# A change to a kernel

A Trainium2 kernel in raw Bass. Each change is traced through the code before it is run; then its result is given, and at the end why.

## The inputs

From the reference program:

~~~python
D_MODEL = 1024
BATCH = 1
SEQ = 256
DEPTH = 2
ATT_HEADS = 8
ATT_HEAD_DIM = 64
ATT_V_DIM = 2 * ATT_HEAD_DIM
ROPE_DIM = ATT_HEAD_DIM // 4
ROPE_THETA = 500000.0
Q_BLOCK = 128
SSM_INNER = 2 * D_MODEL
SSM_HEAD_DIM = 64
SSM_HEADS = SSM_INNER // SSM_HEAD_DIM
SSM_GROUPS = 8
SSM_STATE = 128
SSM_CONV = 5
SSM_CHUNK = 128
DT_MIN = 0.001
DT_MAX = 0.1
PEER_HEADS = 8
PEER_KEYS = 128
PEER_EXPERTS = PEER_KEYS * PEER_KEYS
PEER_KEY_DIM = 256
PEER_HALF = PEER_KEY_DIM // 2
PEER_TOPK = 16
PEER_BLOCK = 128
RMS_EPS = 1e-6
Q_COLS = ATT_HEADS * 2 * ATT_HEAD_DIM
K_COLS = ATT_HEADS * 2 * ATT_HEAD_DIM
V_COLS = ATT_HEADS * ATT_V_DIM
Z_COLS = SSM_INNER
XBC_COLS = SSM_INNER + 2 * SSM_GROUPS * SSM_STATE
DT_COLS = 2 * SSM_HEADS
GATE_COLS = 2 * D_MODEL
IN_COLS = Q_COLS + K_COLS + V_COLS + Z_COLS + XBC_COLS + DT_COLS + GATE_COLS
kernel_name = "hybrid_diffattn_ssd_peer_encoder"
~~~

The reference program's inputs, by name, type and shape:

~~~text
x: float32 [1, 256, 1024]
positions: int32 [1, 256]
norm1_g: float32 [2, 1024]
w_in: float32 [2, 1024, 11328]
gate_b: float32 [2, 2048]
diff_lam: float32 [2, 4, 64]
subln_g: float32 [2, 128]
w_att_br: float32 [2, 1024, 1024]
conv_w: float32 [2, 5, 4096]
conv_b: float32 [2, 4096]
dt_bias: float32 [2, 2, 32]
a_log: float32 [2, 2, 32]
d_skip: float32 [2, 32]
ssm_norm_g: float32 [2, 2048]
w_ssm_br: float32 [2, 2048, 1024]
w_out: float32 [2, 1024, 1024]
norm2_g: float32 [2, 1024]
peer_wq: float32 [2, 1024, 2048]
peer_keys: float32 [2, 8, 2, 128, 128]
peer_u: float32 [2, 16384, 1024]
peer_v: float32 [2, 16384, 1024]
final_g: float32 [1024]
~~~

## The kernel

This version passes the check below. Parts that the changes do not touch are left out, as marked.

~~~python
import math
from contextlib import ExitStack
import numpy as np
import concourse.bass as bass
from concourse import mybir
F32 = mybir.dt.float32
U32 = mybir.dt.uint32
I32 = mybir.dt.int32
ALU = mybir.AluOpType
ACT = mybir.ActivationFunctionType
AX = mybir.AxisListType
DEPTH, SEQ, DM = 2, 256, 1024
P = 128
TB = SEQ // P
KD = DM // P
HEADS, HD, VD = 8, 64, 128
ROPE = HD // 4
THETA = 500000.0
INNER, SH, SP_, GROUPS, STATE, CONV = 2048, 32, 64, 8, 128, 5
HPG = SH // GROUPS
XT = INNER // P
NXBC = (INNER + 2 * GROUPS * STATE) // P
PH, PK, TOPK = 8, 128, 16
EXPERTS = PK * PK
SLOTS = PH * TOPK
# ... lines 26 to 35 stand in the diff
    _at += _s
NPAR = _at
CONST_SIZES = [("ident", P), ("tri_le", P), ("tri_ge", P), ("ones", P), ("prot", P), ("iota", TOPK), ("freq", 1)]
CONST = {}
_at = 0
for _n, _s in CONST_SIZES:
    CONST[_n] = (_at, _at + _s)
    _at += _s
NCONST = _at
RING = 16
QUAD = 4
QUADS = RING // QUAD
WAVES = SLOTS // RING
# ... lines 49 to 51 left out
        self.sem, self.per_layer = sem, per_layer
    def at(self, layer, n):
        return layer * self.per_layer + n
# ... lines 55 to 60 left out
    def wait(self):
        self.eng.wait_ge(self.count.sem, self.count.at(self.layer, self.n))
def bc(ap, axis, n):
    shape = list(ap.shape)
    shape.insert(axis, n)
    return ap.unsqueeze(axis).broadcast_to(shape)
def encoder_kernel(nc, x, positions, consts, params, w_stream, w_dt, keys_t, norm2_rows, final_row,
                   peer_u, peer_v, out):
    with ExitStack() as ctx:
        base = [(nc.sbuf_base + 63) // 64 * 64]
        end = nc.sbuf_usable_end
        def place(at, name, shape, dt=F32):
            size = int(np.prod(shape[1:])) * 4
            assert at + size <= end, (name, at + size, end)
            return nc.alloc_sbuf_tensor_at(name, shape, dt, offset=at), (at + size + 31) // 32 * 32
# ... lines 76 to 78 left out
        x_tok = fixed("x_tok", [P, TB, DM])
        hT = fixed("hT", [P, KD, SEQ])
        w_ring = fixed("w_ring", [P, 2, 4096])
        cst = fixed("cst", [P, NCONST])
        cos_t = fixed("cos_t", [P, SEQ])
        sin_t = fixed("sin_t", [P, SEQ])
        par_all = fixed("par_all", [P, DEPTH, NPAR])
        par = fixed("par", [P, NPAR])
        wdt_all = fixed("wdt_all", [P, DEPTH, KD * 2 * SH])
# ... lines 88 to 100 left out
        def const(name):
            return cst[:, CONST[name][0]:CONST[name][1]]
        def param(name, i=0, n=None):
            a = PARAM[name][0] + i
            return par[:, a:(PARAM[name][1] if n is None else a + n)]
        ident, tri_le, tri_ge, ones = const("ident"), const("tri_le"), const("tri_ge"), const("ones")
        arena = base[0]
        at = arena
        xbc, at = place(at, "xbc", [P, NXBC, SEQ])
        qk, at = place(at, "qk", [P, 2 * HEADS, SEQ])
        x_fwd, _ = place(at - 2 * HEADS * SEQ * 4, "x_fwd", [P, TB, INNER])
        attT, _ = place(at, "attT", [P, KD, SEQ])
        x_bwd, _ = place(at, "x_bwd", [P, TB, INNER])
        v_tok, at = place(at + KD * SEQ * 4, "v_tok", [P, TB, DM])
        zT, at = place(at, "zT", [P, XT, SEQ])
        gateT, at = place(at, "gateT", [P, 2 * KD, SEQ])
        temps = at
        m_mat, at = place(at, "m_mat", [P, 2, 6, HPG, P])
        cbm, at = place(at, "cbm", [P, 2, 6, P])
        a_tri, at = place(at, "a_tri", [P, 4, HPG, P])
        y_grp, at = place(at, "y_grp", [P, 2, TB, HPG * SP_])
        dt_v, at = place(at, "dt_v", [P, TB, 2 * SH])
        a_v, at = place(at, "a_v", [P, TB, 2 * SH])
        f_col, at = place(at, "f_col", [P, TB, 2 * SH])
        off_b, at = place(at, "off_b", [P, 2 * SH])
        sp, at2 = place(temps + 16384, "sp", [P, 6, TB * 2 * SH])
        c_tmp, at2 = place(at2, "c_tmp", [P, 2, 2, SEQ])
        xn, _ = place(temps, "xn", [P, TB, DM])
        rot_tmp, at2 = place(at2, "rot_tmp", [P, 2, SEQ])
        e_buf, a3 = place(temps, "e_buf", [P, 2, 2, TB, SEQ])
        wT, a3 = place(a3, "wT", [P, 2, TB, SEQ])
        o_sq, a3 = place(temps, "o_sq", [P, TB * HEADS, VD])
        s_tmp, a3 = place(temps, "s_tmp", [P, 4, SEQ])
        y_sq2, _ = place(temps, "y_sq2", [P, 2, 2, SEQ])
        r_bc, _ = place(temps + 8192, "r_bc", [P, SEQ])
        trig, _ = place(temps, "trig", [P, 4, SEQ])
        pos_i, _ = place(temps + 8192, "pos_i", [P, SEQ], I32)
        o_view = a_tri[:].rearrange("p t r l -> p (t r l)").rearrange("p (b h e) -> p b h e", b=TB, h=HEADS)
        at = arena
        ring, at = place(at, "ring", [P, RING, DM])
# ... lines 141 to 149 stand in the diff
        best, at = place(at, "best", [P, TB, PH, TOPK])
        posn, at = place(at, "posn", [P, TB, PH, TOPK], U32)
        idxf, at = place(at, "idxf", [P, 2 * PH, TOPK])
        ab_u, at = place(at, "ab_u", [P, 2, SLOTS], U32)
        ab_f, at = place(at, "ab_f", [P, 2, SLOTS])
        selv, at = place(at, "selv", [P, 2, SLOTS])
        ex_i, at = place(at, "ex_i", [P, TB, SLOTS], U32)
# ... lines 157 to 165 stand in the diff
        def two(b):
            return bank[b][:].rearrange("p (j t) -> p j t", j=2)
        def once(name):
            return ctx.enter_context(nc.semaphore(name))
        def sem(name, per_layer):
            return Count(once(name), per_layer)
        setup_loaded = once("setup_loaded")
        chunk_loaded = [sem(f"chunk_loaded{i}", 16 * CHUNKS // 2) for i in range(2)]
        chunk_begun = sem("chunk_begun", CHUNKS)
# ... lines 175 to 180 left out
        sq_done = sem("sq_done", 2)
# ... lines 182 to 184 left out
        bank_full = sem("bank_full", FILLS)
        bank_empty = sem("bank_empty", FILLS)
# ... lines 187 to 223 left out
        y_copied = sem("y_copied", GROUPS)
        y_turned = sem("y_turned", GROUPS)
        yz_ready = sem("yz_ready", GROUPS)
        ysq_ready = sem("ysq_ready", XT // 2)
        ysq_used = sem("ysq_used", XT // 2)
        yms_ready = sem("yms_ready", 1)
        yrms_ready = sem("yrms_ready", 1)
# ... lines 231 to 240 stand in the diff
        quad_free = sem("quad_free", QUADS * WAVES_LAYER)
        gelu_done = sem("gelu_done", TB)
        wgt_ready = sem("wgt_ready", TB)
        diag_ready = sem("diag_ready", TB * 3 * QUADS * WAVES)
        diag_used = sem("diag_used", 2 + TB * 3 * QUADS * WAVES)
        dve_step = sem("dve_step", DVE_STEPS)
        out_ready = once("out_ready")
# ... lines 248 to 252 left out
        def _(sync):
# ... lines 254 to 256 left out
            sync.dma_start(pos_i[:], positions.broadcast_to([P, SEQ])).then_inc(setup_loaded, 16)
            sync.dma_start(wdt_all[:], w_dt.rearrange("l p n -> p l n")).then_inc(setup_loaded, 16)
            for s in range(2):
                sync.dma_start(w_ring[:, s, :], w_stream[s]).then_inc(chunk_loaded[s].sem, 16)
            with sync.Fori(0, DEPTH * CHUNKS // 2 - 1) as i:
                for s in range(2):
                    sync.wait_ge(chunk_begun.sem, 2 * i + s + 2)
                    sync.dma_start(w_ring[:, s, :], w_stream[bass.ds(2 * i + s + 2, 1)].rearrange("a p n -> p (a n)"))\
                        .then_inc(chunk_loaded[s].sem, 16)
            sync.wait_ge(out_ready, 1)
            sync.dma_start(out[0].rearrange("(b p) d -> p b d", p=P), h2[:]).then_inc(stored, 16)
            sync.wait_ge(stored, 16)
        @block.tensor
        def _(pe):
            def wait(sig, n, L):
                pe.wait_ge(sig.sem, sig.at(L, n))
            def wait_alone(sig, value):
                value = pe.to_reg(value)
                pe.wait_ge(setup_loaded, 80)
                pe.wait_ge(sig.sem, value)
            pe.wait_ge(setup_loaded, 80)
            with pe.Fori(0, DEPTH) as L:
                def chunk_wait(c):
                    wait(chunk_loaded[c % 2], 16 * (c // 2 + 1), L)
                def turn_normed(u):
                    wait(xn_ready, u + 1, L)
                    for j in range(4):
                        for k in (2 * j, 2 * j + 1):
                            for b in range(TB):
                                ins = pe.transpose(two(j)[:, k % 2, b * P:(b + 1) * P],
                                                   xn[:, b, k * P:(k + 1) * P], ident)
                        ins.then_inc(bank_full.sem, 1)
                def project(slot, rhs, b0, full, ks=KD, tiles=4, free=lambda j: None):
                    w = w_ring[:, slot, :].rearrange("p (k n) -> p k n", k=ks)
                    for j in range(tiles):
                        if j % 2 == 0:
                            free(j // 2)
                        for k in range(ks):
                            ins = pe.matmul(two(b0 + j // 2)[:, j % 2, :], w[:, k, j * P:(j + 1) * P],
                                            rhs(k), start=(k == 0), stop=(k == ks - 1))
                            if j == 0 and k == 0:
                                ins.then_inc(chunk_begun.sem, 1)
                        if j % 2 == 1:
                            ins.then_inc(full.sem, 1)
                def half(c, u, m):
                    if u == 0:
                        chunk_wait(c)
                    wait(bank_empty, m - 1, L)
                    w = w_ring[:, c % 2, :].rearrange("p (k n) -> p k n", k=KD)
                    for j in (2 * u, 2 * u + 1):
                        for k in range(KD):
                            ins = pe.matmul(two(m % 2)[:, j % 2, :], w[:, k, j * P:(j + 1) * P], hT[:, k, :],
                                            start=(k == 0), stop=(k == KD - 1))
                            if j == 0 and k == 0:
                                ins.then_inc(chunk_begun.sem, 1)
                    ins.then_inc(bank_full.sem, 1)
                turn_normed(0)
                wait_alone(bank_empty, bank_empty.at(L, 4))
                with pe.Fori(0, 2) as i:
                    for s in range(2):
                        pe.wait_ge(chunk_loaded[s].sem, chunk_loaded[s].at(L, 16 * (i + 1)))
                        w = w_ring[:, s, :].rearrange("p (k n) -> p k n", k=KD)
                        for j in range(4):
                            m = 2 * s + j // 2
                            if j % 2 == 0:
                                pe.wait_ge(bank_empty.sem, bank_empty.at(L, M_QK + 4 * i + m - 1))
                            for k in range(KD):
                                ins = pe.matmul(two(m % 2)[:, j % 2, :], w[:, k, j * P:(j + 1) * P], hT[:, k, :],
                                                start=(k == 0), stop=(k == KD - 1))
                                if j == 0 and k == 0:
                                    ins.then_inc(chunk_begun.sem, 1)
                            if j % 2 == 1:
                                ins.then_inc(bank_full.sem, 1)
                for c in range(2):
                    for i in range(4 * c, 4 * c + 4):
                        wait(bank_empty, M_QK + i + 1, L)
# ... lines 333 to 336 left out
                    chunk_wait(C_V + c)
                    w = w_ring[:, c, :].rearrange("p (k n) -> p k n", k=KD)
                    for b in range(TB):
                        m = M_V + 2 * c + b
                        wait(bank_empty, m - 1, L)
                        for k in range(KD):
                            ins = pe.matmul(bank[m % 2][:], hT[:, k, b * P:(b + 1) * P], w[:, k, :],
                                            start=(k == 0), stop=(k == KD - 1))
                            if b == 0 and k == 0:
                                ins.then_inc(chunk_begun.sem, 1)
                        ins.then_inc(bank_full.sem, 1)
# ... lines 348 to 399 left out
                for j in range(4):
# ... lines 401 to 403 left out
                    ins.then_inc(bank_full.sem, 1)
                wait(bank_empty, M_ATT + 4, L)
                wait(cums_copied, 1, L)
                for c in range(2):
                    chunk_wait(C_ATT + c)
# ... lines 409 to 450 left out
                for g in range(GROUPS):
# ... lines 452 to 455 left out
                    if g < len(beside):
                        half(beside[g], 0, M_Z + 2 + 2 * g)
# ... lines 458 to 464 left out
                    for l in range(TB):
                        terms = [(0, 0, x_fwd), (2, 0, x_bwd), (5, 1, x_bwd)] if l == 0 else \
                                [(1, 1, x_fwd), (3, 1, x_bwd), (4, 0, x_fwd)]
                        for r in range(HPG):
                            h = HPG * g + r
                            col = l * HPG * SP_ + r * SP_
                            for n, (t, s, xs) in enumerate(terms):
                                ins = pe.matmul(bank[5 + p][:, col:col + SP_], m_mat[:, p, t, r, :],
                                                xs[:, s, h * SP_:(h + 1) * SP_], start=(n == 0), stop=(n == 2))
                    ins.then_inc(y_done.sem, 1)
                    if g < len(beside):
                        half(beside[g], 1, M_Z + 3 + 2 * g)
# ... lines 477 to 479 left out
                    for j in range(2):
                        for l in range(TB):
                            ins = pe.transpose(two(7)[:, j, l * P:(l + 1) * P], y_grp[:, p, l, j * P:(j + 1) * P], ident)
                    ins.then_inc(y_turned.sem, 1)
                for i in range(XT // 2):
                    wait(ysq_ready, i + 1, L)
                    for u in range(2):
                        ins = pe.matmul(bank[4][:, 0:SEQ], ones, y_sq2[:, i % 2, u, :],
# ... lines 488 to 490 left out
                wait(bank_empty, M_GSSM + 4, L)
                for c in range(4):
                    chunk_wait(C_SSM + c)
                    project(c % 2, lambda k: zT[:, k, :], c, mix_full, ks=XT, tiles=2)
                wait(mix_empty, 8, L)
                for c in range(2):
                    chunk_wait(C_OUT + c)
                    w = w_ring[:, c, :].rearrange("p (k n) -> p k n", k=KD)
                    for b in range(TB):
                        for k in range(KD):
                            ins = pe.matmul(bank[2 * c + b][:], gateT[:, k, b * P:(b + 1) * P], w[:, k, :],
                                            start=(k == 0), stop=(k == KD - 1))
                            if b == 0 and k == 0:
# ... lines 504 to 524 stand in the diff
                        wait(bank_empty, FILLS, L)
                    for n in range(2):
                        ins = pe.matmul(bank[b0 + n][:], ident, x_tok[:, b, n * 512:(n + 1) * 512], start=True,
                                        stop=False, skip_group_check=True)
                        if b == 0:
                            ins.then_inc(diag_used.sem, 1)
                    with pe.Fori(0, WAVES) as w:
                        for q in range(QUADS):
                            pe.wait_ge(gathered[q].sem,
                                       gathered[q].at(L, 16 * QUAD * (WAVES * (2 * b + 1) + w + 1)))
                            for s in range(3):
                                pe.wait_ge(diag_ready.sem, diag_ready.at(L, 3 * (QUADS * (WAVES * b + w) + q) + s + 1))
                                for n in range(2):
                                    ins = pe.matmul(bank[b0 + n][:], diag[:, s, :],
                                                    ring[:, QUAD * q + s, n * 512:(n + 1) * 512],
# ... lines 540 to 542 left out
        def _(act):
            def wait(sig, n, L):
                act.wait_ge(sig.sem, sig.at(L, n))
            def wait_alone(sig, value):
                value = act.to_reg(value)
                act.wait_ge(setup_loaded, 80)
                act.wait_ge(sig.sem, value)
            def squares(u, L):
                for b in range(TB):
                    ins = act.activation(xn[:, b, :], x_tok[:, b, :], ACT.Square, accum_out=ssq[:, b:b + 1])
# ... lines 553 to 555 left out
            def gained(m0, gain, L):
                for j in range(4):
                    wait(bank_full, m0 + j + 1, L)
                    for k in (2 * j, 2 * j + 1):
                        ins = act.activation(hT[:, k, :], two(j)[:, k % 2, :], ACT.Copy, scale=param(gain, k, 1))
                    ins.then_inc(bank_empty.sem, 1)
# ... lines 562 to 566 left out
            with act.Fori(0, DEPTH) as L:
# ... lines 568 to 570 left out
                act.activation(aneg[:], param("alog"), ACT.Exp).then_inc(alog_exp.sem, 1)
                gained(0, "n1g", L)
                for i in range(8):
                    wait(bank_full, M_QK + i + 1, L)
                    act.activation(qk[:, 2 * i:2 * i + 2, :], two(i % 2), ACT.Copy).then_inc(bank_empty.sem, 1)
                for i in range(4):
                    c, b = divmod(i, 2)
                    wait(bank_full, M_V + i + 1, L)
                    act.activation(v_tok[:, b, c * 512:(c + 1) * 512], bank[i % 2][:], ACT.Copy).then_inc(bank_empty.sem, 1)
# ... lines 580 to 585 left out
                def exps(h):
# ... lines 587 to 590 left out
                    for c in range(2):
                        for b in range(TB):
                            ins = act.activation(e_buf[:, p, c, b, :], two(2 + c)[:, b, :], ACT.Exp,
                                                 bias=nb[:, p, c, b:b + 1], scale=HD ** -0.5,
                                                 accum_out=sums[:, p, c, b:b + 1])
                    ins.then_inc(exp_done.sem, 1)
                def raw(j):
                    wait(bank_full, M_XBC + j + 1, L)
                    act.activation(xbc[:, 2 * j:2 * j + 2, :], two(j % 2), ACT.Copy).then_inc(bank_empty.sem, 1)
# ... lines 600 to 603 left out
                for h in range(HEADS):
# ... lines 605 to 613 left out
                    act.activation(wT[:, p], two(4 + p), ACT.Copy).then_inc(wT_ready.sem, 1)
# ... lines 615 to 617 left out
                def gate(m, tile):
                    wait(bank_full, m + 1, L)
# ... lines 620 to 622 left out
                    ins.then_inc(bank_empty.sem, 1)
# ... lines 624 to 628 left out
                for j in range(4):
                    wait(bank_full, M_ATT + j + 1, L)
                    act.activation(attT[:, 2 * j:2 * j + 2, :], two(4 + j), ACT.Copy, scale=subg[:, 0:1])\
                        .then_inc(bank_empty.sem, 1)
                def aside(m):
# ... lines 634 to 637 left out
                    wait(bank_full, m + 1, L)
                    act.activation(zT[:, 2 * i:2 * i + 2, :], two(i % 2), ACT.Silu).then_inc(bank_empty.sem, 1)
                def copy_y(g):
# ... lines 641 to 643 left out
                    act.activation(y_grp[:, g % 2], bank[5 + g % 2][:].rearrange("p (l n) -> p l n", l=TB), ACT.Copy)\
# ... lines 645 to 649 left out
                def cross_exps(g, t):
# ... lines 651 to 654 left out
                    for r in range(HPG):
                        ins = act.activation(m_mat[:, g % 2, t, r, :], bank[2 + src % 2][:, r * P:(r + 1) * P], ACT.Exp,
                                             bias=off_b[:, col + r:col + r + 1])
                    ins.then_inc(offexp_done.sem, 1)
                def cross_cb(g):
# ... lines 660 to 662 left out
                    act.activation(cbm[:, g % 2, 4:6, :], bank[4][:, P:3 * P].rearrange("p (t l) -> p t l", t=2), ACT.Copy)\
                        .then_inc(cboff_copied.sem, 1)
                aside(M_Z)
                aside(M_Z + 1)
# ... lines 667 to 671 left out
                for g in range(GROUPS):
# ... lines 673 to 675 left out
                    if g < 5:
                        aside(M_Z + 2 + 2 * g)
# ... lines 678 to 682 left out
                    if g < 5:
                        aside(M_Z + 3 + 2 * g)
# ... lines 685 to 687 left out
                        wait(ysq_used, i - 1, L)
                    act.activation(y_sq2[:, i % 2], zT[:, 2 * i:2 * i + 2, :], ACT.Square).then_inc(ysq_ready.sem, 1)
                wait(yms_ready, 1, L)
                act.activation(r_bc[:], r_bc[:], ACT.Sqrt).then_inc(yrms_ready.sem, 1)
                wait(mix_empty, 12, L)
                act.dma_start(keys[:], keys_t[bass.ds(L, 1)].rearrange("a p (t k) -> p (a t) k", k=PK))\
                    .then_inc(peer_loaded.sem, 16)
                act.dma_start(g2row[:], norm2_rows[bass.ds(L, 1)].broadcast_to([P, DM])).then_inc(peer_loaded.sem, 16)
# ... lines 696 to 713 stand in the diff
                    with act.Fori(0, WAVES) as w:
                        for q in range(QUADS):
                            for s in range(3):
                                n = 3 * (QUADS * (WAVES * b + w) + q) + s
                                wait_alone(diag_used, diag_used.at(L, n + 1))
                                act.activation(diag[:, s, :], ident, ACT.Copy,
                                               scale=wgt[:, b, bass.ds(RING * w + QUAD * q + s, 1)])\
                                    .then_inc(diag_ready.sem, 1)
            wait(x_ready, 1, DEPTH)
            act.dma_start(g2row[:], final_row.broadcast_to([P, DM])).then_inc(peer_loaded.sem, 16)
            squares(0, DEPTH)
        @block.vector
        def _(dve):
            def wait(sig, n, L):
                dve.wait_ge(sig.sem, sig.at(L, n))
            def wait_alone(sig, value):
                value = dve.to_reg(value)
                dve.wait_ge(setup_loaded, 80)
                dve.wait_ge(sig.sem, value)
# ... lines 733 to 743 left out
            trig_do(dve.tensor_scalar(trig[:, 0, :], trig[:, 0, :], const("freq"), None, ALU.mult))
            for side, quarter in ((2, 0.0), (3, 0.25)):
                trig_do(dve.tensor_scalar(trig[:, 1, :], trig[:, 0, :], 1.0 / (2 * math.pi), quarter, ALU.mult, ALU.add))
                trig_do(dve.tensor_scalar(trig[:, 1, :], trig[:, 1, :], MAGIC, None, ALU.add))
                trig_do(dve.tensor_scalar(trig[:, 1, :], trig[:, 1, :], -MAGIC, None, ALU.add))
                for n, t in enumerate((T1, T2, T3)):
                    trig_do(dve.scalar_tensor_tensor(out=trig[:, side, :], in0=trig[:, 1, :], scalar=-t,
                                                     in1=trig[:, 0 if n == 0 else side, :], op0=ALU.mult, op1=ALU.add))
                if quarter:
                    trig_do(dve.tensor_scalar(trig[:, side, :], trig[:, side, :], math.pi / 2, None, ALU.add))
# ... lines 754 to 756 left out
            with dve.Fori(0, DEPTH) as L:
                st = Steps(dve, dve_step, L)
                def step(ins):
                    st.do(ins)
                    st.wait()
# ... lines 762 to 764 left out
                def normed(u):
                    wait(sq_done, u + 1, L)
                    dve.tensor_scalar(rms[:], ssq[:], 1.0 / DM, EPS, ALU.mult, ALU.add).then_inc(ms_ready.sem, 1)
# ... lines 768 to 778 left out
                dve.tensor_reduce(lam2[:], lamp[:], AX.X, ALU.add).then_inc(lam_in.sem, 1)
# ... lines 780 to 785 left out
                for i in range(HEADS):
# ... lines 787 to 792 left out
                    dve.tensor_tensor(pair, pair, rot_tmp[:], ALU.add).then_inc(rot_empty.sem, 1)
                wait(dt_proj, 1, L)
                dve.tensor_tensor(sp[:, 0, :].rearrange("p (b n) -> p b n", b=TB),
                                  bank[3][:, 0:2 * 2 * SH].rearrange("p (b n) -> p b n", b=TB),
                                  bc(param("dtb"), 1, TB), ALU.add).then_inc(dt_abs_in.sem, 1)
# ... lines 798 to 811 left out
                dve.tensor_tensor(a_v[:], dt_v[:], bc(aneg[:], 1, TB), ALU.mult).then_inc(a_ready.sem, 1)
# ... lines 813 to 822 left out
                def convolve(j):
                    wait(bank_empty, M_XBC + j + 1, L)
# ... lines 825 to 871 left out
                dve.tensor_scalar(ossq[:], ossq[:], 1.0 / VD, EPS, ALU.mult, ALU.add).then_inc(oms_ready.sem, 1)
                wait(orms_ready, 1, L)
                step(dve.reciprocal(ossq[:], ossq[:]))
                dve.tensor_tensor(o16, o16, bc(ossq[:], 2, VD), ALU.mult).then_inc(att_normed.sem, 1)
# ... lines 876 to 880 left out
                wait(bank_empty, M_ATT, L)
                for i in range(4):
                    wait(mix_full, i + 1, L)
                    g = gateT[:, 2 * i:2 * i + 2, :]
                    dve.tensor_tensor(g, two(i), g, ALU.mult).then_inc(mix_empty.sem, 1)
# ... lines 886 to 906 left out
                def decay_times_cb(g):
# ... lines 908 to 913 left out
                    for t in range(4):
                        wait(dec_exp, 4 * g + t + 1, L)
                        dve.tensor_tensor(m_mat[:, p, t], m_mat[:, p, t], bc(cbm[:, p, t, :], 1, HPG), ALU.mult)
                    wait(offexp_done, 2 * g + 2, L)
                    wait(cboff_copied, g + 1, L)
                    dve.tensor_tensor(m_mat[:, p, 4:6], m_mat[:, p, 4:6], bc(cbm[:, p, 4:6, :], 2, HPG), ALU.mult)\
                        .then_inc(m_ready.sem, 1)
                def skip_and_gate(g):
                    wait(y_turned, g + 1, L)
                    for j in range(2):
                        t = 2 * g + j
                        ins = dve.scalar_tensor_tensor(out=xbc[:, t, :], in0=xbc[:, t, :], scalar=param("dsk", t, 1),
                                                       in1=two(7)[:, j, :], op0=ALU.mult, op1=ALU.add)
                    step(ins)
                    wait(bank_empty, M_Z + g + 1, L)
# ... lines 929 to 943 left out
                for t in range(XT):
                    wait(ysq_ready, t // 2 + 1, L)
                    ins = dve.tensor_scalar(zT[:, t, :], zT[:, t, :], param("sng", t, 1), None, ALU.mult)
                ins.then_inc(m_scaled.sem, 1)
                wait(ysq_used, XT // 2, L)
                dve.tensor_scalar(r_bc[:], bank[4][:, 0:SEQ], 1.0 / INNER, EPS, ALU.mult, ALU.add)\
                    .then_inc(yms_ready.sem, 1)
                wait(yrms_ready, 1, L)
                wait(bank_empty, M_NORM2, L)
                step(dve.reciprocal(r_bc[:], r_bc[:]))
                step(dve.tensor_tensor(gateT[:, KD:2 * KD, :], gateT[:, KD:2 * KD, :], bc(r_bc[:], 1, KD), ALU.mult))
                for i in range(4):
                    wait(mix_full, 4 + i + 1, L)
                    step(dve.tensor_tensor(s_tmp[:, 0:2, :], two(i), gateT[:, KD + 2 * i:KD + 2 * i + 2, :], ALU.mult))
                    g = gateT[:, 2 * i:2 * i + 2, :]
                    dve.tensor_tensor(g, g, s_tmp[:, 0:2, :], ALU.add).then_inc(mix_empty.sem, 1)
                    wait(mix_empty, 4 + i + 1, L)
                for i in range(4):
                    c, b = divmod(i, 2)
                    wait(mix_full, 8 + i + 1, L)
                    xs = x_tok[:, b, c * 512:(c + 1) * 512]
                    dve.tensor_tensor(xs, bank[i][:], xs, ALU.add).then_inc(mix_empty.sem, 1)
                normed(1)
# ... lines 967 to 975 stand in the diff
                    for t in top:
                        ins = dve.max_index(idxs[:, b, t, 0:8], vals[:, b, t, 0:8], sc[:, b, t, :])
                    step_alone(ins)
                    for t in top:
                        ins = dve.match_replace(sc[:, b, t, :], vals[:, b, t, 0:8], sc[:, b, t, :], NEG)
                    step_alone(ins)
                    for t in top:
                        ins = dve.max(vals[:, b, t, 8:16], sc[:, b, t, :])
                    step_alone(ins)
# ... lines 985 to 1053 stand in the diff
                        ins = dve.tensor_tensor(x_tok[:, b, n * 512:(n + 1) * 512], bank[4 + 2 * b + n][:],
                                                acc_v[:, n * 512:(n + 1) * 512], ALU.add)
                    ins.then_inc(x_ready.sem, 1)
                    wait_alone(x_ready, x_ready.at(L, b + 2))
                assert st.n == DVE_STEPS, st.n
            dve.wait_ge(sq_done.sem, sq_done.at(DEPTH, 1))
            dve.tensor_scalar(rms[:], ssq[:], 1.0 / DM, EPS, ALU.mult, ALU.add).then_inc(ms_ready.sem, 1)
            dve.wait_ge(rms_ready.sem, rms_ready.at(DEPTH, 1))
            dve.reciprocal(rstd[:], rms[:]).then_inc(fin_step, 1)
            dve.wait_ge(fin_step, 1)
            dve.wait_ge(peer_loaded.sem, peer_loaded.at(DEPTH, 16))
            for b in range(TB):
                ins = dve.scalar_tensor_tensor(out=h2[:, b, :], in0=x_tok[:, b, :], scalar=rstd[:, b:b + 1], in1=g2row[:],
# ... lines 1067 to 1069 left out
        def _(pool):
            def wait(sig, n, L):
                pool.wait_ge(sig.sem, sig.at(L, n))
            def wait_alone(*waits):
                waits = [(sig, pool.to_reg(value)) for sig, value in waits]
                pool.wait_ge(setup_loaded, 80)
                for sig, value in waits:
                    pool.wait_ge(sig.sem, value)
            pool.wait_ge(setup_loaded, 80)
            with pool.Fori(0, DEPTH) as L:
                wait(a_ready, 1, L)
                wait(bank_full, M_ATT + 4, L)
                for g in range(GROUPS):
                    for t in range(4):
                        d, b = divmod(t, 2)
                        if g >= 1:
                            wait(f_done, 4 * (g - 1) + t + 1, L)
                        pool.tensor_tensor(a_tri[:, t], bc(tri_ge if d else tri_le, 1, HPG),
                                           bc(a_v[:, b, d * SH + HPG * g:d * SH + HPG * (g + 1)], 2, P), ALU.mult)\
                            .then_inc(atri_ready.sem, 1)
                def wave(b, table, w, half, opening):
                    n = WAVES * (2 * b + table) + w
                    pool.tensor_copy(stage[:, half, :], ex_i[:, b, bass.ds(RING * w, RING)]).then_inc(staged.sem, 1)
                    for q in range(QUADS):
# ... lines 1094 to 1096 left out
                        if not (opening and b == 0 and table == 0):
                            waits.append((quad_free, quad_free.at(L, QUADS * (n - 1) + q + 1)))
                        if table == 0 and b > 0:
                            waits.append((diag_used, diag_used.at(L, 2 + 3 * QUADS * WAVES * b)))
                        if table == 1 and not opening:
                            waits.append((diag_used, diag_used.at(L, 2 + 3 * (QUADS * (WAVES * b + w - 1) + q + 1))))
                        wait_alone(*waits)
                        for s in range(QUAD):
                            r = QUAD * q + s
                            pool.indirect_dma_start(ring[:, r, :], None, peer_v if table else peer_u,
# ... lines 1107 to 1120 stand in the diff
def _features(v):
    return v.reshape(DEPTH, -1, P).transpose(0, 2, 1)
def _rows(v):
    return np.broadcast_to(v.reshape(DEPTH, 1, -1), (DEPTH, P, v[0].size))
def _constants():
    c = np.zeros((P, NCONST), np.float32)
    col = {k: slice(*v) for k, v in CONST.items()}
    i = np.arange(P)
# ... lines 1129 to 1132 left out
    half = ROPE // 2
    prot = np.zeros((P, P), np.float32)
    freq = np.zeros(P, np.float32)
    for c0 in range(0, P, HD):
        for j in range(half):
            prot[c0 + half + j, c0 + j] = -1.0
            prot[c0 + j, c0 + half + j] = 1.0
            freq[c0 + j] = freq[c0 + half + j] = np.float32(THETA ** (-2.0 * j / ROPE))
    c[:, col["prot"]] = prot
    c[:, col["iota"]] = np.arange(TOPK)
    c[:, col["freq"]] = freq[:, None]
    return c
def kernel(x, positions, norm1_g, w_in, gate_b, diff_lam, subln_g, w_att_br, conv_w, conv_b, dt_bias, a_log, d_skip,
# ... lines 1146 to 1155 left out
    w_stream = np.concatenate([
        _columns(w[:, :, q0:v0], 4), _columns(w[:, :, v0:z0], 2), _columns(w[:, :, x0:d0], 8),
        _columns(w[:, :, g0:g0 + DM], 2), _columns(a["w_att_br"], 2), _columns(w[:, :, z0:x0], 4),
        _columns(w[:, :, g0 + DM:n], 2), _columns(a["w_ssm_br"], 4), _columns(a["w_out"], 2), _columns(a["peer_wq"], 4)], axis=1)
# ... lines 1160 to 1162 left out
    row0 = np.array([[l * EXPERTS] for l in range(DEPTH)], np.float32)
    params = np.concatenate([
        _features(a["norm1_g"]), _features(a["norm2_g"]), _features(a["ssm_norm_g"]), conv, _features(a["conv_b"]),
        _features(a["gate_b"]), _features(a["subln_g"]), _features(skip), _rows(a["dt_bias"]), _rows(a["a_log"]),
        _rows(a["diff_lam"]), _rows(lam_init), _rows(row0)], axis=2)
# ... lines 1168 to 1181 left out
    ins, maps = [], {}
# ... lines 1183 to 1190 left out
~~~

## The check

Each version is built for the chip and then run in the instruction-level simulator with its race detector on. The run must end, and the outputs must be finite and agree with the reference within bounds. A version can fail by a data race, a semaphore race, a deadlock, NaN or inf, wrong values, a read of memory that it has not written, or a refusal by the build. The simulator fills memory that was never written with NaN and refuses most reads of bytes that still belong to an earlier tile.

## Change 1, to the kernel above

~~~diff
--- before.py
+++ after.py
@@ -26,10 +26,14 @@
 EPS = 1e-6
 NEG = -3.0e38
 C_QK, C_V, C_XBC, C_GATT, C_ATT, C_Z, C_GSSM, C_SSM, C_OUT, C_WQ, CHUNKS = 0, 4, 6, 14, 16, 18, 22, 24, 28, 30, 34
-M_QK, M_V, M_XBC, M_GATT, M_ATT, M_Z, M_GSSM, M_NORM2, M_QRY, M_KEYS, FILLS = 4, 12, 16, 32, 36, 40, 48, 52, 56, 64, 72
+M_QK, M_V, M_XBC, M_GATT, M_ATT, M_Z, M_GSSM, M_NORM2, M_ROUTE, FILLS = 4, 12, 16, 32, 36, 40, 48, 52, 56, 72
+ROUTE_FILLS = [("q", 0), ("q", 1), ("q", 2), ("s", 0, 0), ("s", 0, 1), ("q", 3), ("q", 4), ("s", 1, 0), ("s", 1, 1),
+               ("q", 5), ("q", 6), ("s", 2, 0), ("s", 2, 1), ("q", 7), ("s", 3, 0), ("s", 3, 1)]
 PARAM_SIZES = [("n1g", KD), ("n2g", KD), ("sng", XT), ("cw", NXBC * CONV), ("cb", NXBC), ("gb", 2 * KD),
                ("sub", 1), ("dsk", XT), ("dtb", 2 * SH), ("alog", 2 * SH), ("lam", 4 * HD), ("laminit", 1), ("row0", 1)]
 PARAM = {}
+FILL = {f: M_ROUTE + i for i, f in enumerate(ROUTE_FILLS)}
+PARTS = PH // 2
 _at = 0
 for _n, _s in PARAM_SIZES:
     PARAM[_n] = (_at, _at + _s)
@@ -141,9 +145,8 @@
         sc, at = place(at, "sc", [P, TB, 2 * PH, PK])
         h2, at = place(at, "h2", [P, TB, DM])
         keys, at = place(at, "keys", [P, 2 * PH, PK])
-        qryT, _ = place(at, "qryT", [P, 2 * PH, SEQ])
-        cand, at = place(at, "cand", [P, PH, TOPK, TOPK])
-        eq, at = place(at, "eq", [P, PH, TOPK, TOPK])
+        cand, at = place(at, "cand", [P, 2, TOPK, TOPK])
+        eq, at = place(at, "eq", [P, 2, TOPK, TOPK])
         g2row, at = place(at, "g2row", [P, DM])
         vals, at = place(at, "vals", [P, TB, 2 * PH, TOPK])
         idxs, at = place(at, "idxs", [P, TB, 2 * PH, TOPK], U32)
@@ -157,9 +160,10 @@
         gsum, at = place(at, "gsum", [P, TB, PH])
         gate_w, at = place(at, "gate_w", [P, TB, PH, TOPK])
         act_u, at = place(at, "act_u", [P, TB, SLOTS])
+        stage, at = place(at, "stage", [P, 2, RING], U32)
+        qryT, _ = place(at, "qryT", [P, 2 * PH, SEQ])
         gel, at = place(at, "gel", [P, TB, SLOTS])
         wgt, at = place(at, "wgt", [P, TB, SLOTS])
-        stage, at = place(at, "stage", [P, 2, RING], U32)
         diag, at = place(at, "diag", [P, 3, P])
         acc_v, at = place(at, "acc_v", [P, DM])
         bank = [ctx.enter_context(nc.psum_tensor(f"bank{i}", [P, 512], F32)) for i in range(8)]
@@ -231,10 +235,9 @@
         m_scaled = sem("m_scaled", 1)
         peer_loaded = sem("peer_loaded", 32)
         h2_ready = sem("h2_ready", 1)
-        sc_copied = sem("sc_copied", 8)
         best_shift = sem("best_shift", TB)
         best_exp = sem("best_exp", TB)
-        experts_ready = sem("experts_ready", TB)
+        experts_ready = sem("experts_ready", TB * PARTS)
         WAVES_LAYER = 2 * TB * WAVES
         staged = sem("staged", WAVES_LAYER)
         gathered = [sem(f"gathered{q}", 16 * QUAD * WAVES_LAYER) for q in range(QUADS)]
@@ -504,21 +507,31 @@
                                 ins.then_inc(chunk_begun.sem, 1)
                         ins.then_inc(mix_full.sem, 1)
                 turn_normed(1)
-                wait(bank_empty, M_QRY, L)
-                for c in range(4):
-                    chunk_wait(C_WQ + c)
-                    m = M_QRY + 2 * c
-                    project(c % 2, lambda k: hT[:, k, :], 0, bank_full, free=lambda j: wait(bank_empty, m + j - 1, L))
-                wait(peer_loaded, 32, L)
-                for i in range(8):
-                    b, c = divmod(i, 4)
-                    m = M_KEYS + i
-                    wait(bank_empty, M_KEYS if i == 0 else m - 3, L)
-                    for j in range(4):
-                        t = 4 * c + j
-                        ins = pe.matmul(bank[m % 4][:, j * PK:(j + 1) * PK], qryT[:, t, b * P:(b + 1) * P], keys[:, t, :],
-                                        start=True, stop=True)
-                    ins.then_inc(bank_full.sem, 1)
+                wait(bank_empty, M_ROUTE, L)
+                for kind, i, *block_of in ROUTE_FILLS:
+                    if kind == "q":
+                        c, u = divmod(i, 2)
+                        if u == 0:
+                            chunk_wait(C_WQ + c)
+                        wait(bank_empty, FILL["q", i - 2] + 1 if i >= 2 else M_ROUTE, L)
+                        w = w_ring[:, c % 2, :].rearrange("p (k n) -> p k n", k=KD)
+                        for j in (2 * u, 2 * u + 1):
+                            for k in range(KD):
+                                ins = pe.matmul(two(i % 2)[:, j % 2, :], w[:, k, j * P:(j + 1) * P], hT[:, k, :],
+                                                start=(k == 0), stop=(k == KD - 1))
+                                if j == 0 and k == 0:
+                                    ins.then_inc(chunk_begun.sem, 1)
+                        ins.then_inc(bank_full.sem, 1)
+                    else:
+                        b = block_of[0]
+                        if i == 0 and b == 0:
+                            wait(peer_loaded, 32, L)
+                        wait(bank_empty, FILL["q", 2 * i + 1] + 1, L)
+                        for j in range(4):
+                            t = 4 * i + j
+                            ins = pe.matmul(bank[2 + b][:, j * PK:(j + 1) * PK], qryT[:, t, b * P:(b + 1) * P],
+                                            keys[:, t, :], start=True, stop=True)
+                        ins.then_inc(bank_full.sem, 1)
                 for b in range(TB):
                     b0 = 4 + 2 * b
                     if b == 0:
@@ -696,18 +709,18 @@
                 squares(1, L)
                 gained(M_NORM2, "n2g", L)
                 wait(h2_ready, 1, L)
-                for i in range(8):
-                    wait(bank_full, M_QRY + i + 1, L)
-                    act.activation(qryT[:, 2 * i:2 * i + 2, :], two(i % 2), ACT.Copy).then_inc(bank_empty.sem, 1)
-                for i in range(8):
-                    b, c = divmod(i, 4)
-                    wait(bank_full, M_KEYS + i + 1, L)
-                    act.activation(sc[:, b, 4 * c:4 * c + 4, :], bank[i % 4][:].rearrange("p (t k) -> p t k", k=PK), ACT.Copy)\
-                        .then_inc(bank_empty.sem, 1)
+                for kind, i, *block_of in ROUTE_FILLS:
+                    if kind == "q":
+                        wait(bank_full, FILL["q", i] + 1, L)
+                        act.activation(qryT[:, 2 * i:2 * i + 2, :], two(i % 2), ACT.Copy).then_inc(bank_empty.sem, 1)
+                    else:
+                        b = block_of[0]
+                        wait(bank_full, FILL["s", i, b] + 1, L)
+                        act.activation(sc[:, b, 4 * i:4 * i + 4, :], bank[2 + b][:].rearrange("p (t k) -> p t k", k=PK),
+                                       ACT.Copy).then_inc(bank_empty.sem, 1)
                 for b in range(TB):
                     wait(best_shift, b + 1, L)
                     act.activation(gate_w[:, b], gate_w[:, b], ACT.Exp).then_inc(best_exp.sem, 1)
-                for b in range(TB):
                     wait(quad_free, QUADS * WAVES * (2 * b + 1), L)
                     act.activation(gel[:, b, :], act_u[:, b, :], ACT.Gelu).then_inc(gelu_done.sem, 1)
                     wait(wgt_ready, b + 1, L)
@@ -967,9 +980,10 @@
                 wait(peer_loaded, 32, L)
                 wait(xn_ready, 2, L)
                 dve.tensor_tensor(h2[:], xn[:], bc(g2row[:], 1, TB), ALU.mult).then_inc(h2_ready.sem, 1)
-                for b in range(TB):
-                    wait_alone(bank_empty, bank_empty.at(L, M_KEYS + 4 * (b + 1)))
-                    top = range(2 * PH)
+                def route(c, b):
+                    wait_alone(bank_empty, bank_empty.at(L, FILL["s", c, b] + 1))
+                    top = range(4 * c, 4 * c + 4)
+                    heads = range(2 * c, 2 * c + 2)
                     for t in top:
                         ins = dve.max(vals[:, b, t, 0:8], sc[:, b, t, :])
                     step_alone(ins)
@@ -985,69 +999,90 @@
                     for t in top:
                         ins = dve.max_index(idxs[:, b, t, 8:16], vals[:, b, t, 8:16], sc[:, b, t, :])
                     step_alone(ins)
-                    wait(bank_empty, FILLS, L)
-                    v4 = vals[:, b].rearrange("p (h c) k -> p h c k", c=2)
+                    v4 = vals[:, b, 4 * c:4 * c + 4].rearrange("p (h c) k -> p h c k", c=2)
                     step_alone(dve.tensor_tensor(cand[:], bc(v4[:, :, 0, :], 3, TOPK), bc(v4[:, :, 1, :], 2, TOPK), ALU.add))
                     flat = cand[:].rearrange("p h i j -> p h (i j)")
-                    for h in range(PH):
-                        ins = dve.max(best[:, b, h, 0:8], flat[:, h, :])
+                    for h in heads:
+                        ins = dve.max(best[:, b, h, 0:8], flat[:, h % 2, :])
                     step_alone(ins)
-                    for h in range(PH):
-                        ins = dve.max_index(posn[:, b, h, 0:8], best[:, b, h, 0:8], flat[:, h, :])
+                    for h in heads:
+                        ins = dve.max_index(posn[:, b, h, 0:8], best[:, b, h, 0:8], flat[:, h % 2, :])
                     step_alone(ins)
-                    for h in range(PH):
-                        ins = dve.match_replace(flat[:, h, :], best[:, b, h, 0:8], flat[:, h, :], NEG)
+                    for h in heads:
+                        ins = dve.match_replace(flat[:, h % 2, :], best[:, b, h, 0:8], flat[:, h % 2, :], NEG)
                     step_alone(ins)
-                    for h in range(PH):
-                        ins = dve.max(best[:, b, h, 8:16], flat[:, h, :])
+                    for h in heads:
+                        ins = dve.max(best[:, b, h, 8:16], flat[:, h % 2, :])
                     step_alone(ins)
-                    for h in range(PH):
-                        ins = dve.max_index(posn[:, b, h, 8:16], best[:, b, h, 8:16], flat[:, h, :])
+                    for h in heads:
+                        ins = dve.max_index(posn[:, b, h, 8:16], best[:, b, h, 8:16], flat[:, h % 2, :])
                     step_alone(ins)
-                    pv = posn[:, b].rearrange("p h k -> p (h k)")
-                    dve.tensor_scalar(ab_u[:, 0, :], pv, 4, None, ALU.logical_shift_right)
-                    dve.tensor_scalar(ab_u[:, 1, :], pv, 15, None, ALU.bitwise_and)
-                    step(dve.tensor_copy(idxf[:], idxs[:, b]))
-                    step(dve.tensor_copy(ab_f[:], ab_u[:]))
-                    i4 = idxf[:].rearrange("p (h c) k -> p h c k", c=2)
-                    for c in range(2):
-                        step(dve.tensor_tensor(eq[:].rearrange("p h k j -> p (h k) j"), bc(ab_f[:, c, :], 2, TOPK),
-                                               bc(const("iota"), 1, SLOTS), ALU.is_equal))
-                        step(dve.tensor_tensor(eq[:], eq[:], bc(i4[:, :, c, :], 2, TOPK), ALU.mult))
-                        step(dve.tensor_reduce(selv[:, c, :], eq[:].rearrange("p h k j -> p (h k) j"), AX.X, ALU.add))
-                    step(dve.scalar_tensor_tensor(out=selv[:, 0, :], in0=selv[:, 0, :], scalar=float(PK),
-                                                  in1=selv[:, 1, :], op0=ALU.mult, op1=ALU.add))
-                    dve.tensor_scalar(ex_i[:, b, :], selv[:, 0, :], param("row0"), None, ALU.add)\
+                    slots = slice(2 * c * TOPK, 2 * (c + 1) * TOPK)
+                    pv = posn[:, b].rearrange("p h k -> p (h k)")[:, slots]
+                    dve.tensor_scalar(ab_u[:, 0, slots], pv, 4, None, ALU.logical_shift_right)
+                    dve.tensor_scalar(ab_u[:, 1, slots], pv, 15, None, ALU.bitwise_and)
+                    step(dve.tensor_copy(idxf[:, 4 * c:4 * c + 4], idxs[:, b, 4 * c:4 * c + 4]))
+                    step(dve.tensor_copy(ab_f[:, :, slots], ab_u[:, :, slots]))
+                    i4 = idxf[:, 4 * c:4 * c + 4].rearrange("p (h c) k -> p h c k", c=2)
+                    for half in range(2):
+                        step(dve.tensor_tensor(eq[:].rearrange("p h k j -> p (h k) j"), bc(ab_f[:, half, slots], 2, TOPK),
+                                               bc(const("iota"), 1, 2 * TOPK), ALU.is_equal))
+                        step(dve.tensor_tensor(eq[:], eq[:], bc(i4[:, :, half, :], 2, TOPK), ALU.mult))
+                        step(dve.tensor_reduce(selv[:, half, slots], eq[:].rearrange("p h k j -> p (h k) j"), AX.X, ALU.add))
+                    step(dve.scalar_tensor_tensor(out=selv[:, 0, slots], in0=selv[:, 0, slots], scalar=float(PK),
+                                                  in1=selv[:, 1, slots], op0=ALU.mult, op1=ALU.add))
+                    dve.tensor_scalar(ex_i[:, b, slots], selv[:, 0, slots], param("row0"), None, ALU.add)\
                         .then_inc(experts_ready.sem, 1)
+                def shift(b):
                     dve.tensor_tensor(gate_w[:, b], best[:, b], best[:, b, :, 0:1].broadcast_to([P, PH, TOPK]),
                                       ALU.subtract).then_inc(best_shift.sem, 1)
+                def softmax(b):
                     wait(best_exp, b + 1, L)
                     step(dve.tensor_reduce(gsum[:, b], gate_w[:, b], AX.X, ALU.add))
                     step(dve.reciprocal(gsum[:, b], gsum[:, b]))
                     step_alone(dve.tensor_tensor(gate_w[:, b], gate_w[:, b], bc(gsum[:, b], 2, TOPK), ALU.mult))
+                def dots(b, w):
+                    for q in range(QUADS):
+                        dve.wait_ge(gathered[q].sem, gathered[q].at(L, 16 * QUAD * (WAVES * 2 * b + w + 1)))
+                        for s in range(QUAD):
+                            row = ring[:, QUAD * q + s, :]
+                            ins = dve.scalar_tensor_tensor(out=row, in0=row, scalar=1.0, in1=h2[:, b, :],
+                                                           op0=ALU.mult, op1=ALU.mult,
+                                                           accum_out=act_u[:, b, bass.ds(RING * w + QUAD * q + s, 1)])
+                        ins.then_inc(quad_free.sem, 1)
+                def add_rows(b, w):
+                    for q in range(QUADS):
+                        n = QUADS * (WAVES * (2 * b + 1) + w) + q
+                        dve.wait_ge(gathered[q].sem, gathered[q].at(L, 16 * QUAD * (WAVES * (2 * b + 1) + w + 1)))
+                        dve.wait_ge(quad_free.sem, quad_free.at(L, n))
+                        dve.scalar_tensor_tensor(out=acc_v[:], in0=ring[:, QUAD * q + 3, :],
+                                                 scalar=wgt[:, b, bass.ds(RING * w + QUAD * q + 3, 1)],
+                                                 in1=acc_v[:], op0=ALU.mult, op1=ALU.add).then_inc(quad_free.sem, 1)
                 for b in range(TB):
-                    with dve.Fori(0, WAVES) as w:
-                        for q in range(QUADS):
-                            dve.wait_ge(gathered[q].sem, gathered[q].at(L, 16 * QUAD * (WAVES * 2 * b + w + 1)))
-                            for s in range(QUAD):
-                                row = ring[:, QUAD * q + s, :]
-                                ins = dve.scalar_tensor_tensor(out=row, in0=row, scalar=1.0, in1=h2[:, b, :],
-                                                               op0=ALU.mult, op1=ALU.mult,
-                                                               accum_out=act_u[:, b, bass.ds(RING * w + QUAD * q + s, 1)])
-                            ins.then_inc(quad_free.sem, 1)
+                    if b == 0:
+                        route(0, 0)
+                        route(1, 0)
+                        dots(0, 0)
+                        route(2, 0)
+                        dots(0, 1)
+                        route(3, 0)
+                        shift(0)
+                    softmax(b)
+                    with dve.Fori(2 if b == 0 else 0, WAVES) as w:
+                        dots(b, w)
+                    wait_alone(bank_empty, bank_empty.at(L, FILLS))
                     step(dve.memset(acc_v[:], 0.0))
                     wait(gelu_done, b + 1, L)
                     dve.tensor_tensor(wgt[:, b, :], gel[:, b, :], gate_w[:, b].rearrange("p h k -> p (h k)"), ALU.mult)\
                         .then_inc(wgt_ready.sem, 1)
                     wait_alone(wgt_ready, wgt_ready.at(L, b + 1))
-                    with dve.Fori(0, WAVES) as w:
-                        for q in range(QUADS):
-                            n = QUADS * (WAVES * (2 * b + 1) + w) + q
-                            dve.wait_ge(gathered[q].sem, gathered[q].at(L, 16 * QUAD * (WAVES * (2 * b + 1) + w + 1)))
-                            dve.wait_ge(quad_free.sem, quad_free.at(L, n))
-                            dve.scalar_tensor_tensor(out=acc_v[:], in0=ring[:, QUAD * q + 3, :],
-                                                     scalar=wgt[:, b, bass.ds(RING * w + QUAD * q + 3, 1)],
-                                                     in1=acc_v[:], op0=ALU.mult, op1=ALU.add).then_inc(quad_free.sem, 1)
+                    if b == 0:
+                        for c in range(PARTS):
+                            add_rows(0, c)
+                            route(c, 1)
+                        shift(1)
+                    with dve.Fori(PARTS if b == 0 else 0, WAVES) as w:
+                        add_rows(b, w)
                     wait(quad_free, QUADS * WAVES * (2 * b + 2), L)
                     wait(diag_used, 2 + 3 * QUADS * WAVES * (b + 1), L)
                     for n in range(2):
@@ -1107,14 +1142,17 @@
                                                     bass.IndirectOffsetOnAxis(ap=stage[:, half, r:r + 1], axis=0))\
                                 .then_inc(gathered[q].sem, 16)
                 for b in range(TB):
-                    wait_alone((experts_ready, experts_ready.at(L, b + 1)))
                     for table in range(2):
+                        if table == 0:
+                            wait_alone((experts_ready, experts_ready.at(L, PARTS * b + 1)))
                         wave(b, table, 0, 0, True)
                         wave(b, table, 1, 1, False)
                         with pool.Fori(1, WAVES // 2) as i:
+                            if table == 0:
+                                wait_alone((experts_ready, experts_ready.at(L, PARTS * b + 1 + i)))
                             wave(b, table, 2 * i, 0, False)
                             wave(b, table, 2 * i + 1, 1, False)
-DVE_STEPS = 129
+DVE_STEPS = 249
 def _columns(w, parts):
     d, k, n = w.shape
     return w.reshape(d, k // P, P, parts, n // parts).transpose(0, 3, 2, 1, 4).reshape(d, parts, P, -1)
~~~

### Trace

1. Hunks, in order.
 - Constants: `M_ROUTE`, `ROUTE_FILLS` (16 fills), `FILL`, `PARTS = 4`.
 - Layout: `qryT` leaves the spot under `cand`/`eq`. `cand` and `eq` shrink to 2 heads. `g2row` and everything after it move down. `stage` goes before `qryT`, and `qryT` now lies under `gel`, `wgt`, `diag`, `acc_v`.
 - Semaphores: `sc_copied` removed; `experts_ready` is now `TB * PARTS` per layer.
 - PE: query and score fills are interleaved over banks 0, 1 (q) and 2, 3 (s).
 - ACT: copies follow the same order; the Exp and Gelu loops merge.
 - DVE: `route(c, b)`, `shift`, `softmax`, `dots`, `add_rows` are interleaved.
 - Pool: waits per part.
 - `DVE_STEPS` goes from 129 to 249.

2. Fill counts. `M_ROUTE` = 56, with 16 fills, ends at 72 = `FILLS`. FILL: q0 56, q1 57, q2 58, s00 59, s01 60, q3 61, q4 62, s10 63, s11 64, q5 65, q6 66, s20 67, s21 68, q7 69, s30 70, s31 71. Does PE overwrite an undrained bank? q2 waits for 57, the copy of q0 out of bank 0. q7 waits for `FILL["q",5]+1` = 66. s10 waits for `FILL["q",3]+1` = 62, past s00's copy (60) and s01's (61). s31 waits for 70, past s21's 69. ACT drains in list order, so each count names its copy. The same wait covers the `qryT` tiles: s(i) reads tiles 4i to 4i+3, written by q(2i) and q(2i+1). Banks are sound.

3. Chunks: q(2c) waits for chunk `C_WQ + c`; `chunk_begun` increments at `j == 0`, so once per chunk and only for u = 0. That is four increments, as `project` gave.

4. Steps: one `route` has 5 top steps, 1 for `cand`, 5 on `flat`, 2 copies, 6 in the `half` loop and 1 final, which is 20. The old code had 2 × 20; the new has 8 × 20, so 129 + 120 = 249. The constant agrees.

5. Pool: part c writes `ex_i` slots 32c to 32c+31, and waves 2c and 2c+1 read them. Waves 0 and 1 wait for 4b+1; loop trip i = 1 waits for 4b+2 for waves 2 and 3; i = 3 waits for 4b+4. Can it deadlock? Wave 1 needs `quad_free` from `dots(0, 0)`, which needs only wave 0, issued after part 0. Wave 2 needs `dots(0, 1)`, issued after `route(2, 0)`, which depends on scores alone. `dots` for waves 2 to 7 follow all routes of b = 0. For b = 1, `route(c, 1)` comes after `add_rows(0, c)`, while Pool still feeds table 1. The ACT merge has Exp(0), Gelu(0), the diag loop, then Exp(1): `shift(0)` precedes `softmax(0)`, and `shift(1)` precedes the rest of `add_rows`, which does not need Exp(1). No cycle.

6. Overlay of `qryT` on `gel`, `wgt`, `diag`, `acc_v`: DVE's `memset(acc_v)` follows `wait_alone(bank_empty, ... FILLS)`. That count comes from ACT's copy of s31, which waited for PE's last read of `qryT`. `gel` and `diag` are written by ACT after the same copy. `wgt` comes after the memset. Closed.

7. Now the moved addresses, in bytes from `arena`. First layout: `xbc` 32×256×4 = 32768; `qk` 16384 gives 49152; `v_tok` starts at 49152+8192 = 57344 and ends at 65536; `zT` ends at 81920; `gateT` ends at 98304. So `temps` = 98304, and `xn` = [98304, 106496), with `xn[:, 1, :]` = [102400, 106496).

8. Second layout: `ring` 16×1024×4 = 65536; `sc` 2×16×128×4 = 16384 gives 81920; `h2` 8192 gives 90112; `keys` 8192 gives 98304. Lines 141 to 149 are all in the diff, so nothing hides between. Before: `cand`, `eq` took 16384, and `g2row` began at 114688, clear of `xn`. After: `cand` [98304, 100352), `eq` [100352, 102400), `g2row` [102400, 106496). All sizes are multiples of 32, so no rounding enters. `g2row` is now exactly `xn[:, 1, :]`.

9. Are the two lifetimes disjoint? ACT issues `act.dma_start(g2row[:], norm2_rows[...])` with only `wait(mix_empty, 12, L)` before it. Next comes `squares(1, L)`, whose printed body is `act.activation(xn[:, b, :], x_tok[:, b, :], ACT.Square, ...)` for b = 0, 1. No wait on `peer_loaded` stands between. The DMA writes [102400, 106496) asynchronously while ACT writes the same bytes. The Trainium skill's DMA page says data has landed only once the completion semaphore holds its full increment, so issuing from ACT orders nothing. The first wait for 32 on ACT's side is none at all; DVE's `wait(peer_loaded, 32, L)` stands after `normed(1)`.

10. Could a missing line rescue it? The ACT lines from the DMA to `squares(1, L)` are continuous across print and diff (693 to 696), and `def squares` goes directly to its loop. Even were the order fixed, `h2 = xn * g2row` needs both contents live at once: for b = 1 the two operands are the same bytes. Either the gain or the normed row is lost.

11. The tail repeats it: `act.dma_start(g2row[:], final_row...)` then `squares(0, DEPTH)` writes `xn[:, 1, :]` with the DMA in flight.

12. Other overlaps of `cand`/`eq` with `xn[:, 0, :]`: `route` runs on DVE after the h2 product and after `bank_empty` past 59, which follows ACT's `h2_ready` wait and PE's transposes of `xn`. Closed. Total space: `stage` ends at 120000, `qryT` at 136384, less than the old end by 3584 bytes. Fits.

13. Weighing: the collision of `g2row` and `xn[:, 1, :]` is present on every schedule, in layer 0, before the routing begins. Its first form is two unordered writes, DMA against ACT; wrong values in `h2` would follow from it. With the race detector on, the forecast is a data race.

Verdict before the run: it fails with a data race (chance of passing: 3 in 100).

### Result

The version failed with a data race.

~~~text
RaceCondition: Single-core race (core 0)
WRITE(xn_89) without proper synchronization with prior op WRITE(g2row_105) that updates peer_loaded to 32, but this WRITE only waited on peer_loaded >= 0. The prior op is SDMA packets on HWDGE queue of Activation (qActDynamicHW) engines 0,1,2,3,4,5,6,7,8,9,10,11,12,13,14,15 (#1 on engine 0).
Prior Instruction I-3252 : ACT DMACopy out=[dt.float32@g2row_105_set:[[1024, 128], [1, 1024]], R64[Activation_bcreg0_lo:Activation_bcreg0_hi]] in=[dt.float32@in_norm2_rows_set:R[Activation_tmp_3250][[0, 128], [1, 1024]], R64[Activation_bcreg0_lo:Activation_bcreg0_hi]] queue=qActDynamicHW mode=Copy oob_is_err=True cce_op=AluOpType.bypass single_packet=False ant_dge_precooked=True  update:S[peer_loaded]+=16
Current Instruction I-3254 : ACT Activation out=[dt.float32@xn_89_set+1024:[[2048, 128], [1, 1024]], dt.float32@ssq_58_set+1:[[2, 128], [1, 1]]] in=[dt.float32@x_tok_49_set+1024:[[2048, 128], [1, 1024]], 0, 1, 0] func=ActivationFunctionType.Square  update:S[sq_done]++1
~~~

## Trying a fix

Steps 8 and 9 found it: I-3252 is the gain DMA into `g2row`, I-3254 the b = 1 Square (`xn_89_set+1024`), which waits `peer_loaded >= 0`, not 32. Step 10 shows a wait cannot suffice; moving `g2row` past `vals` and `idxs` also cures step 11's tail.

~~~diff
--- before.py
+++ after.py
@@ -148,7 +148,7 @@
         cand, at = place(at, "cand", [P, 2, TOPK, TOPK])
         eq, at = place(at, "eq", [P, 2, TOPK, TOPK])
-        g2row, at = place(at, "g2row", [P, DM])
         vals, at = place(at, "vals", [P, TB, 2 * PH, TOPK])
         idxs, at = place(at, "idxs", [P, TB, 2 * PH, TOPK], U32)
+        g2row, at = place(at, "g2row", [P, DM])
         best, at = place(at, "best", [P, TB, PH, TOPK])
         posn, at = place(at, "posn", [P, TB, PH, TOPK], U32)
~~~

`vals` and `idxs`, 2048 bytes each, fill [102400, 106496), and `g2row` starts where `xn` ends. `route` writes both only after the `h2` product. `g2row` now covers `r_bc`, whose last read precedes `mix_empty` 12. Later offsets and the total stay unchanged. The main risk is a second fault in the interleaved routing or the `qryT` overlay, hidden by the early race; steps 2 to 6 find none. Chance of passing: 87 in 100.

The patched version passed the check.

The pass confirms that the reported race is gone and that no second fault hid behind it in this check; the patched version was not run on a chip. The patch cures the fault by separating the bytes: it adds no wait, keeps the whole change and leaves the arena's end where it was. The one move serves both the layer's gain load and the `final_row` load, so no other place needs mending.

## Why change 1 failed

The deciding rule is that two buffers of different layouts may share bytes only when their lifetimes are apart and ordered. Before the change `g2row` began at 114688, 8192 bytes past the end of `xn`. That distance alone protected the load and the Square, so the code never needed a wait between them.

A chip would be harmed. The Trainium skill's DMA page says that data has landed only at the full semaphore count. The `h2` product also needs the normed row and the gain at once (wrong values likely, not run).

The trace in hindsight. The forecast was right. Steps 7 to 9 decided it: the addresses of both layouts, then the missing `peer_loaded` wait.

The recount agrees on 249 steps, on the fill counts, and on `stage` ending at 120000 with `qryT` ending at 136384, 3584 below the old 139968. The count in step 4 takes `step_alone`, whose body is left out, as one step.

The further faults of steps 10 and 11, the lost operand of `h2` and the same race at the tail, were not reached in the failing run. The patched version has neither, since its `g2row` starts at 106496. Its pass also supports the closures on banks, deadlock and the `qryT` overlay.

To carry over. When a change shrinks or reorders buffers in a hand-placed arena, recompute the address of every later buffer and compare it with the other layouts over the same bytes. Begin with a buffer that a DMA fills early, before the old layout's last use.
